# A change to a kernel

A Trainium2 kernel in Tile for eight cores. Each change is traced through the code before it is run; then its result is given, and at the end why.

## The inputs

From the reference program:

~~~python
D_MODEL = 1024
BATCH = 1
SEQ = 1024
DEPTH = 2
N_MIXERS = 2
N_A_LAYERS = (DEPTH + 1) // 2
N_B_LAYERS = DEPTH // 2
CHUNK = 128
GATE_WIDTH = D_MODEL
GATE_GROUPS = 8
GATE_GROUP_DIM = GATE_WIDTH // GATE_GROUPS
WINDOW_DILATIONS = ((128, 1), (512, 4), (2048, 16))
N_DIL_GROUPS = len(WINDOW_DILATIONS)
ATT_HEADS = 8
HEAD_DIM = 64
ATT_WIDTH = ATT_HEADS * HEAD_DIM
N_BUCKETS = 32
MAX_EXACT = N_BUCKETS // 2
REL_MAX_DISTANCE = max(w for w, _ in WINDOW_DILATIONS)
D_FF = 4 * D_MODEL
EPS = 1e-6
NEG_INF = -1e30
kernel_name = "interleaved_gmlp_dilated_attention_trunk"
_drawn_inputs = setup_float32
def setup_float32(seed: int = 0) -> dict:
    key = jax.random.key(0)
    ks = jax.random.split(key, 16)
    f32 = jnp.float32
    nrm = lambda k, shape, s: jax.random.normal(k, shape, f32) * s
    qkv_cols = 3 * N_DIL_GROUPS * ATT_HEADS * HEAD_DIM
    return {
        "x": jax.random.normal(ks[0], (BATCH, SEQ, D_MODEL), f32),
        "mix_norm_g": 1.0 + nrm(ks[1], (DEPTH, D_MODEL), 0.05),
        "mlp_norm_g": 1.0 + nrm(ks[2], (DEPTH, D_MODEL), 0.05),
        "final_norm_g": 1.0 + nrm(ks[3], (D_MODEL,), 0.05),
        "a_w_in": nrm(ks[4], (N_A_LAYERS, D_MODEL, 2 * GATE_WIDTH), D_MODEL ** -0.5),
        "a_ln_g": 1.0 + nrm(ks[5], (N_A_LAYERS, GATE_WIDTH), 0.05),
        "a_ln_b": nrm(ks[6], (N_A_LAYERS, GATE_WIDTH), 0.02),
        "a_w_s": nrm(ks[7], (N_A_LAYERS, GATE_GROUPS, CHUNK, CHUNK), CHUNK ** -0.5),
        "a_b_s": 1.0 + nrm(ks[8], (N_A_LAYERS, GATE_GROUPS, CHUNK), 0.1),
        "a_w_out": nrm(ks[9], (N_A_LAYERS, GATE_WIDTH, D_MODEL), GATE_WIDTH ** -0.5),
        "b_w_qkv": nrm(ks[10], (N_B_LAYERS, D_MODEL, qkv_cols), D_MODEL ** -0.5),
        "b_w_out": nrm(ks[11], (N_B_LAYERS, ATT_WIDTH, D_MODEL), ATT_WIDTH ** -0.5),
        "rel_bias": nrm(ks[12], (N_BUCKETS, N_DIL_GROUPS * ATT_HEADS), 0.5),
        "w_up": nrm(ks[13], (DEPTH, D_MODEL, D_FF), D_MODEL ** -0.5),
        "w_down": nrm(ks[14], (DEPTH, D_FF, D_MODEL), D_FF ** -0.5),
    }
def setup_float32(seed=0):
    import zlib
    import numpy as np
    out = dict(_drawn_inputs(seed))
    spreads = {}
    factors = {'a_ln_g': 2.7, 'a_ln_b': 6.621}
    for name, (base, spread) in spreads.items():
        noise = np.random.default_rng([zlib.crc32(name.encode()), seed]).standard_normal(out[name].shape)
        drawn = base * np.exp(spread * noise) if base else spread * noise
        out[name] = __import__('jax').numpy.asarray(drawn.astype(out[name].dtype))
    for name, factor in factors.items():
        out[name] = (out[name] * factor).astype(out[name].dtype)
    return out
def setup_inputs():
    return {k: jnp.asarray(v).astype(jnp.bfloat16) for k, v in setup_float32(0).items()}
~~~

## The kernel

This version passes the check below. Parts that the changes do not touch are left out, as marked.

~~~python
import contextlib
import math
import ml_dtypes
import numpy as np
from concourse import bass, mybir
from concourse.libnrt import PhysicalAddress
from concourse.kernels.custom_comms.operand import DstId, remote_transfer
BF = mybir.dt.bfloat16
F32 = mybir.dt.float32
I32 = mybir.dt.int32
ACTF = mybir.ActivationFunctionType
ALU = mybir.AluOpType
AX = mybir.AxisListType
POOL = mybir.EngineType.Pool
GROUP = [list(range(8))]
D = 1024
EPS = 1e-6
NEG = -1e30
L0 = L1 = L2 = 383
def input_shard_spec():
    pair = ("core_a", "core_b")
    return {
        "x": (None, pair, None),
        "a_ln_g": (None, "hbm"),
        "a_ln_b": (None, "hbm"),
        "a_w_s": (None, "hbm", None, None),
        "a_b_s": (None, "hbm", None),
        "a_w_out": (None, "hbm", None),
        "w_up": (None, None, "hbm"),
        "w_down": (None, "hbm", None),
    }
def _bucket(dist):
    dist = np.asarray(dist)
    nf = np.maximum(dist, 1).astype(np.float32)
    large = 16 + (np.log(nf / 16) / math.log(2048 / 16) * 16).astype(np.int32)
    return np.where(dist < 16, dist, np.minimum(large, 31))
def _consts():
# ... lines 38 to 49 left out
    def put(col, dist):
        hot[int(_bucket(np.array([dist]))[0]), col] = 1.0
        neg[0, col] = 0.0
# ... lines 53 to 55 left out
    for i in range(L1):
        d = 255 - i
        if 0 <= d <= 128:
            put(L0 + i, 4 * d)
        if d >= 0 and d % 4 == 0:
            put(L0 + L1 + i, 4 * d)
    b = ml_dtypes.bfloat16
    return c.reshape(128, 512).astype(b), hot.astype(b), neg.astype(b)
def kernel(tc, ins, outs):
    nc = tc.nc
    PE, DVE, ACT, SP, GP = nc.tensor, nc.vector, nc.scalar, nc.sync, nc.gpsimd
# ... lines 67 to 72 left out
    def dep(later, earlier):
        tc.add_manual_dep(
            later.ins,
            earlier.ins.name,
            mybir.DependencyInfo(mybir.DependencyClass.Sync, mybir.DependencyReason.DATA),
            reason="queue order",
        )
    def after(later, earlier):
        tc.add_manual_dep(
            later.ins,
            earlier.ins.name,
            mybir.DependencyInfo(mybir.DependencyClass.NoSync, mybir.DependencyReason.DATA),
            reason="engine order",
        )
    with contextlib.ExitStack() as st:
        cp = st.enter_context(tc.sbuf_pool(name="cp", bufs=1))
        wp = st.enter_context(tc.sbuf_pool(name="wp", bufs=20))
        dp = st.enter_context(tc.tile_pool(name="dp", bufs=1, space=bass.MemoryType.DRAM))
        ps = st.enter_context(tc.psum_pool(name="ps", bufs=4))
        pst = contextlib.ExitStack()
        pb_ = [pst.enter_context(tc.psum_pool(name="pac0", bufs=4))]
        cur = [cp]
        def sb(shape, dt, name, tag=None, bufs=None):
            return cur[0].tile(shape, dt, name=name, tag=tag or name, bufs=bufs)
        def keep(shape, dt, name, tag=None, bufs=None):
            return cp.tile(shape, dt, name=name, tag=tag or name, bufs=bufs)
        def mm(shape=(128, 512), dt=F32):
            return ps.tile(list(shape), dt, name="mm", tag="mm", bufs=4)
        def acc():
            return pb_[0].tile([128, 1024], F32, name="acc", tag="acc", bufs=2)
        def acs():
            return [pb_[0].tile([128, 512], F32, name="ac", tag="ac", bufs=4) for _ in range(2)]
        def tr(shape):
            return mm(shape, BF)
        ones = keep([128, 128], BF, "ones")
        DVE.memset(ones[:], 1.0)
        epsc = keep([128, 1], F32, "epsc")
        DVE.memset(epsc[:], EPS)
        zt = keep([128, 512], BF, "zt")
        DVE.memset(zt[:], 0.0)
        def fill(n):
            for _ in range(n):
                PE.matmul(mm()[:], zt[:, 0:128], zt[:], start=True, stop=True)
        warm = keep([128, 1], F32, "warm")
        ACT.activation(warm[:], epsc[:], ACTF.Sqrt)
        fill(10)
        q0p = keep([128, 8, 128], BF, "q0p")
        k0p = keep([128, 8, 128], BF, "k0p")
        qx = [[keep([128, 8, 128], BF, f"q{g}{ab}") for ab in "ab"] for g in (1, 2)]
# ... lines 122 to 130 left out
        ident, permA, permB, tril = (cpk[:, i, :] for i in range(4))
# ... lines 132 to 140 left out
        def piece(out, in_, depth=3):
            d = SP.dma_start(out=out, in_=in_)
            stream.append(d)
            if depth and len(stream) > depth:
                dep(d, stream[-1 - depth])
            return d
        def chunk(t, src, depth=3):
            n = t.shape[1] // 2
            a = piece(t[:, 0:n], src[:, 0:n], depth)
            piece(t[:, n : 2 * n], src[:, n : 2 * n], depth)
            return a
        wuv = ins["a_w_in"][0].rearrange("(kt p) f -> p kt f", p=128)
        wv = [wp.tile([128, 4, 512], BF, name="w", tag="w") for _ in range(2)]
        wu = [wp.tile([128, 4, 512], BF, name="w", tag="w") for _ in range(2)]
        for i in range(2):
            SP.dma_start(out=wv[i][:], in_=wuv[:, 4 * i : 4 * i + 4, bass.ds(par * 512 + 1024, 512)])
        for i in range(2):
            SP.dma_start(out=wu[i][:], in_=wuv[:, 4 * i : 4 * i + 4, bass.ds(par * 512, 512)])
        def bcast(t, row, n, eng):
            eng.dma_start(out=t[:], in_=bass.AP(row.tensor, row.offset, [[0, 128], [1, n]]))
        wsn = sb([128, 4, 128], BF, "wsn")
# ... lines 162 to 172 left out
        wo = [wp.tile([128, 2, 1024], BF, name="w", tag="w") for _ in range(2)]
        for i in range(2):
            chunk(wo[i], wo_d[:, 2 * i : 2 * i + 2, :])
        def load_up(layer):
            up_d = ins["w_up"][layer].rearrange("(kt p) f -> p kt f", p=128)
            up = [wp.tile([128, 8, 256], BF, name="w", tag="w") for _ in range(8)]
            first = None
            for c in range(8):
                a = chunk(up[c], up_d[:, :, 256 * c : 256 * c + 256])
                first = first or a
            return up, first
        def load_dn(layer):
            dn_d = ins["w_down"][layer].rearrange("(m p) n -> p m n", p=128)
            dn = [wp.tile([128, 2, 1024], BF, name="w", tag="w") for _ in range(8)]
            first = None
            for c in range(8):
                a = chunk(dn[c], dn_d[:, 2 * c : 2 * c + 2, :])
                first = first or a
            return dn, first
# ... lines 192 to 201 left out
        def small(n=1, name="sm"):
            uid[0] += 1
            return keep([128, n], F32, f"{name}{uid[0]}")
        def sumsq(src, p0, p1, out):
            n = src.shape[-1]
            ACT.activation(junk[p0:p1, 0:n], src, ACTF.Square, scale=1.0 / 32.0, accum_out=out)
        def rstd_act(ms, p0, p1):
            r = small()
            ACT.activation(r[p0:p1], ms, ACTF.Sqrt, bias=epsc[p0:p1])
            DVE.reciprocal(r[p0:p1], r[p0:p1])
            return r
        def rstd_dve(cols):
            n = len(cols)
            a, x, t = small(n), small(n), small(n)
            for i, m in enumerate(cols):
                DVE.tensor_scalar(a[:, i : i + 1], m, EPS, 256.0, ALU.add, ALU.mult)
            for i in range(n):
                DVE.tensor_scalar(x[:, i : i + 1].bitcast(I32), a[:, i : i + 1].bitcast(I32), -0.5, 0x5F3759DF, ALU.mult, ALU.add)
            for c in (3.0, 12.0):
                for i in range(n):
                    X, T = x[:, i : i + 1], t[:, i : i + 1]
                    DVE.scalar_tensor_tensor(T, X, a[:, i : i + 1], X, ALU.mult, ALU.mult)
                for i in range(n):
                    X, T = x[:, i : i + 1], t[:, i : i + 1]
                    DVE.scalar_tensor_tensor(X, T, c, X, ALU.subtract, ALU.mult)
            return x
        def pair_move(cc, sem, moves):
            for arm in tc.SwitchCoreId([POOL], n=128):
                pd = PhysicalAddress.from_phys(int(arm) ^ 1)
# ... lines 231 to 244 left out
        def pair_send(moves):
            dsts = [d for _, d in moves]
            with tc.collective(replica_groups=GROUP, shared_outs=dsts, sems=1, alternate_barrier_sems=True) as cc:
                pair_move(cc, cc.sems[0], moves)
                return cc.wait_inc(cc.sems[0], 16, acquire=dsts)
        def pair_send2(moves):
            dsts = [d for _, d in moves]
            with tc.collective(replica_groups=GROUP, shared_outs=dsts, sems=len(moves), alternate_barrier_sems=True) as cc:
                for i, m in enumerate(moves):
                    pair_move(cc, cc.sems[i], [m])
                for i, d in enumerate(dsts):
                    cc.wait_inc(cc.sems[i], 16, acquire=[d])
        def chip_send(dst, src, **kw):
            with tc.collective(replica_groups=GROUP, shared_outs=[dst], sems=1, alternate_barrier_sems=True) as cc:
                inc = cc.remote_dma_broadcast_einops(dst, src, remote_sem=cc.sems[0], **kw)
                return cc.wait_inc(cc.sems[0], inc, acquire=[dst])
        gT = keep([128, 32], F32, "gT")
        t = tr([128, 32])
        PE.transpose(t[:], gn[:], ident[0:32, 0:32])
        DVE.tensor_copy(gT[:], t[:])
        def gcol(which, half=None):
            c0 = 8 * which + (4 * half if half is not None else 0)
            n = 4 if half is not None else 8
            return gT[:, c0 : c0 + n].unsqueeze(2).broadcast_to([128, n, 128])
        def to_feat(src, which, half, dst):
            t = tr([128, 4, 128])
            for k in range(4):
                kt = 4 * half + k
                PE.transpose(t[:, k, :], src[:, 128 * kt : 128 * kt + 128], ident)
            return DVE.tensor_tensor(dst, t[:], gcol(which, half), ALU.mult)
# ... lines 275 to 283 left out
        pv = [mm(), mm()]
        def vproj(s, kts):
            for kt in kts:
                PE.matmul(pv[s][:], yta[:, s, kt, :], wv[kt // 4][:, kt % 4, :], start=kt == 0, stop=kt == 7)
# ... lines 288 to 324 left out
        def hs(nh):
            return slice(512 * nh, 512 * nh + 512)
# ... lines 327 to 330 left out
        for nh in range(2):
# ... lines 332 to 358 left out
        for nh in range(2):
# ... lines 360 to 363 left out
        for nh in range(2):
            for ct in range(4):
                PE.matmul(aown[nh][:], pt[0][:, ct, :], wo[ct // 2][:, ct % 2, hs(nh)], start=False, stop=ct == 3)
        def enter_mlp(a, base, layer):
            hT = [keep([128, 8, 128], BF, f"hT{o}_{layer}", f"hT{o}", 1) for o in range(2)]
            for nh in range(2):
                DVE.tensor_tensor(h16[:, hs(nh)], a[nh][:], base[nh], ALU.add)
                last = to_feat(h16, 2 + layer, nh, hT[0][:, 4 * nh : 4 * nh + 4])
            got = pair_send([(hT[0][:], hT[1][:])])
            if layer == 0:
                dep(fdn0, got)
            ss = small(2)
            for nh in range(2):
                after(DVE.tensor_tensor(h[:, hs(nh)], a[nh][:], base[nh], ALU.add), last)
                sumsq(h[:, hs(nh)], 0, 128, ss[:, nh : nh + 1])
            r2 = small()
            DVE.scalar_tensor_tensor(r2[:], ss[:, 0:1], EPS, ss[:, 1:2], ALU.add, ALU.add)
            DVE.reciprocal(r2[:], r2[:])
            if layer == 0:
                ACT.activation(warm[:], r2[:], ACTF.Exp, scale=0.0)
            return hT, r2
        def relu2(dst, p):
            rl = keep([128, 512], BF, "rl", "rl", 2)
            ACT.activation(rl[:], p, ACTF.Relu)
            DVE.tensor_tensor(dst, rl[:].rearrange("p (a b) -> p a b", b=dst.shape[-1]), rl[:].rearrange("p (a b) -> p a b", b=dst.shape[-1]), ALU.mult)
        hT, r2 = enter_mlp(aown, [q[:] for q in recv], 0)
        stA.close()
        cur[0] = st.enter_context(tc.sbuf_pool(name="pb", bufs=1))
        wq = sb([128, 8, 9, 64], BF, "wq")
        wq_d = ins["b_w_qkv"][0].rearrange("(kt p) (c h e) -> p kt c h e", p=128, c=9, h=8)
        for i, c in enumerate((0, 1, 3, 4, 2, 5, 6, 7, 8)):
            piece(wq[:, :, i, :], wq_d[:, :, c, bass.ds(pid, 1), :].rearrange("p k h e -> p k (h e)"))
        gfin = keep([128, D], BF, "gfin")
        bcast(gfin, ins["final_norm_g"][:], D, SP)
        bo = [wp.tile([128, 2, 1024], BF, name="w", tag="w") for _ in range(2)]
        bo_d = ins["b_w_out"][0].rearrange("(ct p) n -> p ct n", p=128)
        for i in range(2):
            chunk(bo[i], bo_d[:, 2 * i : 2 * i + 2, :])
        def bias_tables():
            LT = L0 + L1 + L2
            vec = sb([1, LT], BF, "vec")
            for i in range(3):
                o = L0 * i
                p = mm([1, 512])
                PE.matmul(p[:, 0:L0], rel[:, i : i + 1], hots[:, o : o + L0], start=True, stop=True)
                DVE.tensor_tensor(vec[:, o : o + L0], p[:, 0:L0], negs[:, o : o + L0], ALU.add)
            vecd = dp.tile([1, LT], BF, name="vecd")
            ACT.dma_start(out=vecd[:], in_=vec[:])
            bt0 = sb([128, 256], BF, "bt0")
            vd = vecd[:]
            ACT.dma_start(out=bt0[:], in_=bass.AP(vd.tensor, vd.offset, [[1, 128], [1, 256]]))
            bt12 = sb([128, 2, 352], BF, "bt12")
            for r4 in range(4):
                ACT.dma_start(out=bt12[32 * r4 : 32 * r4 + 32], in_=bass.AP(vd.tensor, vd.offset + L0, [[1, 32], [L1, 2], [1, 352]]))
            return bt0, bt12
        h1 = [keep([128, 16, 128], BF, f"h1_{o}_0", f"h1_{o}", 1) for o in range(2)]
        for o in range(2):
            if o == 1:
                bt0, bt12 = bias_tables()
            for m4 in range(4):
                p = mm([128, 4, 128])
                for mi in range(4):
                    m = 4 * m4 + mi
                    for kt in range(8):
                        PE.matmul(p[:, mi, :], up0[m // 2][:, kt, 128 * (m % 2) : 128 * (m % 2) + 128], hT[o][:, kt, :], start=kt == 0, stop=kt == 7)
                relu2(h1[o][:, 4 * m4 : 4 * m4 + 4, :], p[:].rearrange("p a b -> p (a b)"))
        def down(a, src, dn, nh, ms=range(16), cs=None):
            for m in ms:
                PE.matmul(a[:, 0 : (cs.stop - cs.start) if cs else 512], src[:, m, :], dn[m // 2][:, m % 2, cs or hs(nh)], start=m == 0, stop=m == 15)
# ... lines 433 to 438 left out
        for nh in range(2):
# ... lines 440 to 442 left out
        for nh in range(2):
            DVE.scalar_tensor_tensor(h[:, hs(nh)], rcv[nh][:], r2[:], h[:, hs(nh)], ALU.mult, ALU.add)
        aw = [pb_[0].tile([128, 512], F32, name="ac", tag="ac", bufs=4) for _ in range(4)]
        settle = []
        def leave0(q):
            cs = slice(256 * q, 256 * q + 256)
            DVE.scalar_tensor_tensor(h16[:, cs], aw[q][:, 0:256], r2[:], h[:, cs], ALU.mult, ALU.add)
            t = tr([128, 2, 128])
            for k in range(2):
                kt = 2 * q + k
                PE.transpose(t[:, k, :], h16[:, 128 * kt : 128 * kt + 128], ident)
            last = DVE.tensor_tensor(ysd[q][:], t[:], gT[:, 8 + 2 * q : 10 + 2 * q].unsqueeze(2).broadcast_to([128, 2, 128]), ALU.mult)
            incs.append(cc.remote_dma_broadcast_einops(evs[q], ysd[q][:].rearrange("p k t -> p (k t)"), remote_sem=cc.sems[q], repeat="R p f -> S p R f"))
            if q:
                cc.wait_inc(cc.sems[q - 1], incs[q - 1], acquire=[evs[q - 1]])
            after(DVE.scalar_tensor_tensor(h[:, cs], aw[q][:, 0:256], r2[:], h[:, cs], ALU.mult, ALU.add), last)
            sumsq(h[:, cs], 0, 128, sp2[:, q : q + 1])
        rrow = sb([2, 128], BF, "rrow")
        rall = sb([2, 8, 128], BF, "rall")
        evs = [ev[:, q].rearrange("p r k t -> p r (k t)") for q in range(4)]
        incs = []
        agx = contextlib.ExitStack()
        cc = agx.enter_context(tc.collective(replica_groups=GROUP, shared_outs=evs + [rall[:]], sems=5, alternate_barrier_sems=True))
        for q in range(4):
            cs = slice(256 * q, 256 * q + 256)
            down(aw[q], h1[0], dn0, None, range(0, 8), cs)
            if q:
                leave0(q - 1)
            down(aw[q], h1[0], dn0, None, range(8, 16), cs)
        leave0(3)
        ss = small()
        DVE.tensor_reduce(ss[:], sp2[:], AX.X, ALU.add)
        r = rstd_dve([ss[:]])
        rl2 = sb([128, 2], BF, "rl2")
        DVE.tensor_copy(rl2[:, 0:1], r[:])
        DVE.tensor_tensor(rl2[:, 1:2], r[:], rl2[:, 0:1], ALU.subtract)
        p = mm([2, 128])
        rowm = PE.matmul(p[:], rl2[:], ident, start=True, stop=True)
        ACT.copy(rrow[:], p[:])
        incs.append(cc.remote_dma_broadcast_einops(rall[:], rrow[:], remote_sem=cc.sems[4], repeat="R p f -> S p R f"))
        cc.wait_inc(cc.sems[3], incs[3], acquire=[evs[3]])
        cc.wait_inc(cc.sems[4], incs[4], acquire=[rall[:]])
        agx.close()
        pst.close()
        pb_[0] = pst.enter_context(tc.psum_pool(name="pac1", bufs=2))
        qka = [acc(), acc()]
        qa = [t_[:, 0:512] for t_ in qka]
        ka = [t_[:, 512:1024] for t_ in qka]
        qk2 = [mm(), mm()]
        def toks(kt, b0, b1):
            return ev[:, kt // 2, b0:b1, kt % 2, :]
        def proj(out, w0, nh, kts):
            first = None
            for kt in kts:
                m = PE.matmul(out, wq[:, kt, w0 : w0 + 2, :], toks(kt, 4 * nh, 4 * nh + 4), start=kt == 0, stop=kt == 7)
                first = first or m
            return first
        def proj3(nh, kts):
            first = proj(qa[nh], 0, nh, kts)
            proj(ka[nh], 2, nh, kts)
            proj(qk2[nh][:], 4, nh, kts)
            return first
        for q in range(2):
            for nh in range(2):
                first = proj3(nh, range(2 * q, 2 * q + 2))
        after(rowm, first)
        proj3(0, range(4, 8))
        Rb = sb([128, 8, 128], F32, "Rb")
        rtok = sb([128, 8], F32, "rtok")
        for nh in range(2):
            p = mm([128, 4, 128])
            rm = PE.matmul(p[:], ones[0:2], rall[:, 4 * nh : 4 * nh + 4, :], start=True, stop=True)
            rcp = ACT.copy(Rb[:, 4 * nh : 4 * nh + 4], p[:])
        after(proj3(1, range(4, 8)), rm)
        p = mm([128, 8])
        for b in range(8):
            PE.matmul(p[:, b : b + 1], rall[:, b, :], ones[0:2, 0:1], start=True, stop=True)
        ACT.copy(rtok[:], p[:])
        kx = [sb([128, 2, 8, 32], BF, f"k{g}") for g in (1, 2)]
        def v4(ap):
            return ap.rearrange("p (b r k) -> p b r k", b=4, r=4)
        def evac_q(src, p0, nh, g):
            bs = slice(4 * nh, 4 * nh + 4)
            for r4 in range(4):
                o0 = 64 * (r4 % 2)
                DVE.scalar_tensor_tensor(
                    qx[g][r4 // 2][o0 : o0 + 64, bs, 32 * r4 : 32 * r4 + 32],
                    v4(src)[:, :, r4, :],
                    0.125,
                    Rb[p0 : p0 + 64, bs, 32 * r4 : 32 * r4 + 32],
                    ALU.mult,
                    ALU.mult,
                )
        def evac_k(src, nh, g):
            bs = slice(4 * nh, 4 * nh + 4)
            rv = Rb[64:128, bs, :].rearrange("p b (ab r k) -> p r ab b k", ab=2, r=2)
            sv = src.rearrange("p (b ab r k) -> p r ab b k", b=4, ab=2, r=2)
            for r2_ in range(2):
                DVE.tensor_tensor(kx[g][64 * r2_ : 64 * r2_ + 64, :, bs, :], sv[:, r2_], rv[:, r2_], ALU.mult)
        v0 = sb([128, 8, 64], BF, "v0")
        v12 = sb([128, 4, 2, 2, 64], BF, "v12")
        def evac_qk(nh):
            bs = slice(4 * nh, 4 * nh + 4)
            DVE.scalar_tensor_tensor(q0p[0:64, bs, :], qa[nh][0:64].rearrange("p (b t) -> p b t", b=4), 0.125, Rb[0:64, bs, :], ALU.mult, ALU.mult)
            evac_q(qa[nh][64:128], 64, nh, 0)
            DVE.tensor_tensor(k0p[0:64, bs, :], ka[nh][0:64].rearrange("p (b t) -> p b t", b=4), Rb[0:64, bs, :], ALU.mult)
            evac_k(ka[nh][64:128], nh, 0)
            evac_q(qk2[nh][0:64], 0, nh, 1)
            evac_k(qk2[nh][64:128], nh, 1)
        def values(nh):
            bs = slice(4 * nh, 4 * nh + 4)
            p = mm([128, 4, 128])
            for kt in range(8):
                PE.matmul(p[:], wq[:, kt, 7:9, :], toks(kt, 4 * nh, 4 * nh + 4), start=kt == 0, stop=kt == 7)
            vt = sb([128, 4, 4, 32], BF, "vt", "vt", 2)
            DVE.tensor_tensor(vt[:].rearrange("p r c k -> p c r k"), p[:].rearrange("p c (r k) -> p c r k", r=4), Rb[:, bs, :].rearrange("p c (r k) -> p c r k", r=4), ALU.mult)
            p = mm([128, 4, 64])
            for b in range(4):
                for kt in range(8):
                    PE.matmul(p[:, b, :], toks(kt, 4 * nh + b, 4 * nh + b + 1).rearrange("p b t -> p (b t)"), wq[:, kt, 6, :], start=kt == 0, stop=kt == 7)
            t = tr([128, 4, 128])
            for r4 in range(4):
                PE.transpose(t[:, r4, :], vt[:, r4].rearrange("p c k -> p (c k)"), ident)
            ACT.copy(v12[:, :, nh].rearrange("p r g d -> p r (g d)"), t[:])
            DVE.tensor_tensor(v0[:, bs], p[:], rtok[:, bs].unsqueeze(2).broadcast_to([128, 4, 64]), ALU.mult)
        osb = sb([128, 8, 64], BF, "osb")
        def block(b):
            n = b + 1
            w0 = 256 if b else 128
            nb = 4 if n <= 4 else 8
            nk = 32 * nb
            s0, s1 = 256 - w0, 256 + 2 * nk
            sp = acc()
            j0 = 256 - 32 * n
            g0, g1, g2 = sp[:, s0:256], sp[:, 256 : 256 + nk], sp[:, 256 + nk : s1]
            b0 = bt0[:, 256 - w0 : 256].rearrange("p (b kk r) -> p b r kk", kk=32, r=4)
            PE.matmul(g0, permA, b0, start=True, stop=False)
            if nk == 128:
                PE.matmul(sp[:, 256:s1], permB, bt12[:, :, j0 : j0 + nk], start=False, stop=False)
            else:
                PE.matmul(g1, permB, bt12[:, 0, j0 : j0 + nk], start=False, stop=False)
                PE.matmul(g2, permB, bt12[:, 1, j0 : j0 + nk], start=True, stop=False)
            kb = b - 1 if b else 0
            PE.matmul(g0, q0p[:, b, :], k0p[:, kb : b + 1, :], start=False, stop=False)
            last1 = nk == 128
            for gi, go in enumerate((g1, g2)):
                for ab in range(2):
                    PE.matmul(go, qx[gi][ab][:, b, :], kx[gi][:, ab, 0:nb, :], start=False, stop=ab == 1 and (gi == 1 or nk == 256))
            nm = sb([128, 1], F32, "nm", "nm", 3)
            DVE.tensor_reduce(nm[:], sp[:, s0:s1], AX.X, ALU.max, negate=True)
            pr = sb([128, 768], BF, "pr", "pr", 3)
            den = sb([128, 1], F32, "den", "den", 3)
            wid = s1 - s0
            ACT.activation(pr[:, 0:wid], sp[:, s0:s1], ACTF.Exp, bias=nm[:], accum_out=den[:])
            rden = sb([128, 1], F32, "rden", "rden", 3)
            DVE.reciprocal(rden[:], den[:])
            nt = wid // 128
            t = tr([128, nt, 128])
            for i in range(nt):
                PE.transpose(t[:, i, :], pr[:, 128 * i : 128 * i + 128], ident)
            ptt = sb([128, 6, 128], BF, "ptt", "ptt", 3)
            nv = nt // 2
            DVE.tensor_copy(ptt[:, 0:nv], t[:, 0:nv])
            ACT.copy(ptt[:, nv:nt], t[:, nv:nt])
            op = mm([128, 4, 64])
            tiles = [v0[:, j, :].unsqueeze(1).broadcast_to([128, 4, 64]) for j in range(kb, b + 1)]
            tiles += [v12[:, :, m, g, :] for g in range(2) for m in range(nb // 4)]
            for i, rhs in enumerate(tiles):
                PE.matmul(op[:], ptt[:, i, :], rhs, start=i == 0, stop=i == nt - 1)
            for r4 in range(4):
                rs = slice(32 * r4, 32 * r4 + 32)
                if r4 % 2:
                    ACT.mul(osb[rs, b, :], op[rs, r4, :], rden[rs])
                else:
                    DVE.tensor_scalar(osb[rs, b, :], op[rs, r4, :], rden[rs], None, ALU.mult)
            return rden
        evac_qk(0)
        values(0)
        block(1)
        evac_qk(1)
        block(2)
        block(3)
        values(1)
        for b in (4, 5, 6, 7):
            block(b)
        rden = block(0)
        ACT.activation(warm[:], rden[:], ACTF.Sqrt)
        fill(10)
        oall = sb([128, 8, 64], BF, "oall")
        a2a = chip_send(oall[:], osb[:], rearrange="R p S f -> S p R f")
        t = tr([128, 4, 128])
        for ct in range(4):
            PE.transpose(t[:, ct, :], oall[:, 2 * ct : 2 * ct + 2, :].rearrange("p a b -> p (a b)"), ident)
        ot = sb([128, 4, 128], BF, "ot")
        DVE.tensor_copy(ot[:], t[:])
        pst.close()
        pb_[0] = st.enter_context(tc.psum_pool(name="pac2", bufs=4))
        a = acs()
        for nh in range(2):
            for ct in range(4):
                PE.matmul(a[nh][:], ot[:, ct, :], bo[ct // 2][:, ct % 2, hs(nh)], start=ct == 0, stop=ct == 3)
        up1, f1 = load_up(1)
        dn1, f2 = load_dn(1)
        dep(f1, rcp)
        hT, r2 = enter_mlp(a, [h[:, hs(nh)] for nh in range(2)], 1)
        h1 = [keep([128, 16, 128], BF, f"h1_{e}_1", f"h1_{e}", 1) for e in range(2)]
        fin = sb([128, 2, 8, 512], BF, "fin", "ev", 1)
        ov = outs[0][0].rearrange("(R kk r) (c d) -> r c kk R d", kk=32, r=4, c=2)
        for e in range(2):
            cs = slice(64 * e, 64 * e + 64)
            for o in (0, 1):
                c0 = 64 * o if e == 0 else 64 * (1 - o)
                for m8 in range(2):
                    p = mm([128, 8, 64])
                    for mi in range(8):
                        m = 8 * m8 + mi
                        for kt in range(8):
                            PE.matmul(p[:, mi, :], up1[m // 2][:, kt, 128 * (m % 2) : 128 * (m % 2) + 128], hT[o][:, kt, cs], start=kt == 0, stop=kt == 7)
                    relu2(h1[e][:, 8 * m8 : 8 * m8 + 8, c0 : c0 + 64], p[:].rearrange("p a b -> p (a b)"))
            (p0, p1), (o0, o1) = ((0, 64), (64, 128)) if e == 0 else ((64, 128), (0, 64))
            a = acs()
            hy = keep([128, D], F32, f"hy{e}", "hy", 1)
            cuts = [slice(0, 512), slice(512, 768), slice(768, 1024)]
            sq = small(3)
            a = a + [mm()]
            for i, cs in enumerate(cuts):
                n = cs.stop - cs.start
                snd = keep([128, 512], BF, f"snd1{e}{i}", f"snd{i % 2}", 2)
                rcv = keep([128, 512], BF, f"rcv1{e}{i}", f"rcv{i % 2}", 2)
                down(a[i], h1[e], dn1, None, cs=cs)
                ACT.copy(snd[o0:o1, 0:n], a[i][o0:o1, 0:n])
                pair_send([(snd[o0:o1, 0:n], rcv[p0:p1, 0:n])])
                H = h[p0:p1, cs]
                DVE.scalar_tensor_tensor(H, a[i][p0:p1, 0:n], r2[p0:p1], H, ALU.mult, ALU.add)
                DVE.scalar_tensor_tensor(H, rcv[p0:p1, 0:n], r2[p0:p1], H, ALU.mult, ALU.add)
                sumsq(H, p0, p1, sq[p0:p1, i : i + 1])
# ... lines 679 to 686 left out
            with tc.collective(replica_groups=GROUP, shared_outs=[fin[q, c] for q, c in parts], sems=4, alternate_barrier_sems=True) as cc:
                incs = [cc.remote_dma_broadcast_einops(fin[q, c], y[q, hs(c)], remote_sem=cc.sems[i], repeat="R p f -> S p R f") for i, (q, c) in enumerate(parts)]
                for i, (q, c) in enumerate(parts):
                    cc.wait_inc(cc.sems[i], incs[i], acquire=[fin[q, c]])
            for i, (q, c) in enumerate(parts):
                (SP, ACT)[i % 2].dma_start(out=ov[2 * e + i % 2, c], in_=fin[q, c])
~~~

## The check

Each version is built for the chip and then run in the instruction-level simulator with its race detector on. The run must end, and the outputs must be finite and agree with the reference within bounds. A version can fail by a data race, a semaphore race, a deadlock, NaN or inf, wrong values, a read of memory that it has not written, or a refusal by the build. The simulator fills memory that was never written with NaN and refuses most reads of bytes that still belong to an earlier tile. Tile gives a tile its slot at its first write; tiles of one tag take their slots in the order in which the code first writes them, while other ready work may be reordered; a deadlock over slots is found when the kernel is built.

## Change 1, to the kernel above

~~~diff
--- before.py
+++ after.py
@@ -84,6 +84,18 @@
             mybir.DependencyInfo(mybir.DependencyClass.NoSync, mybir.DependencyReason.DATA),
             reason="engine order",
         )
+    class InOrder:
+        def __init__(self, eng):
+            self.eng, self.prev = eng, None
+        def __getattr__(self, name):
+            call = getattr(self.eng, name)
+            def issue(*args, **kw):
+                i = call(*args, **kw)
+                if self.prev is not None:
+                    after(i, self.prev)
+                self.prev = i
+                return i
+            return issue
     with contextlib.ExitStack() as st:
         cp = st.enter_context(tc.sbuf_pool(name="cp", bufs=1))
         wp = st.enter_context(tc.sbuf_pool(name="wp", bufs=20))
@@ -395,10 +407,6 @@
             piece(wq[:, :, i, :], wq_d[:, :, c, bass.ds(pid, 1), :].rearrange("p k h e -> p k (h e)"))
         gfin = keep([128, D], BF, "gfin")
         bcast(gfin, ins["final_norm_g"][:], D, SP)
-        bo = [wp.tile([128, 2, 1024], BF, name="w", tag="w") for _ in range(2)]
-        bo_d = ins["b_w_out"][0].rearrange("(ct p) n -> p ct n", p=128)
-        for i in range(2):
-            chunk(bo[i], bo_d[:, 2 * i : 2 * i + 2, :])
         def bias_tables():
             LT = L0 + L1 + L2
             vec = sb([1, LT], BF, "vec")
@@ -473,177 +481,234 @@
         ss = small()
         DVE.tensor_reduce(ss[:], sp2[:], AX.X, ALU.add)
         r = rstd_dve([ss[:]])
-        rl2 = sb([128, 2], BF, "rl2")
-        DVE.tensor_copy(rl2[:, 0:1], r[:])
-        DVE.tensor_tensor(rl2[:, 1:2], r[:], rl2[:, 0:1], ALU.subtract)
-        p = mm([2, 128])
-        rowm = PE.matmul(p[:], rl2[:], ident, start=True, stop=True)
-        ACT.copy(rrow[:], p[:])
-        incs.append(cc.remote_dma_broadcast_einops(rall[:], rrow[:], remote_sem=cc.sems[4], repeat="R p f -> S p R f"))
-        cc.wait_inc(cc.sems[3], incs[3], acquire=[evs[3]])
-        cc.wait_inc(cc.sems[4], incs[4], acquire=[rall[:]])
-        agx.close()
+        P, V, A = InOrder(PE), InOrder(DVE), InOrder(ACT)
         pst.close()
-        pb_[0] = pst.enter_context(tc.psum_pool(name="pac1", bufs=2))
+        pb_[0] = pst.enter_context(tc.psum_pool(name="pac1", bufs=2, reuse_waits="tile"))
         qka = [acc(), acc()]
         qa = [t_[:, 0:512] for t_ in qka]
         ka = [t_[:, 512:1024] for t_ in qka]
         qk2 = [mm(), mm()]
         def toks(kt, b0, b1):
             return ev[:, kt // 2, b0:b1, kt % 2, :]
-        def proj(out, w0, nh, kts):
-            first = None
-            for kt in kts:
-                m = PE.matmul(out, wq[:, kt, w0 : w0 + 2, :], toks(kt, 4 * nh, 4 * nh + 4), start=kt == 0, stop=kt == 7)
-                first = first or m
-            return first
-        def proj3(nh, kts):
-            first = proj(qa[nh], 0, nh, kts)
-            proj(ka[nh], 2, nh, kts)
-            proj(qk2[nh][:], 4, nh, kts)
-            return first
-        for q in range(2):
-            for nh in range(2):
-                first = proj3(nh, range(2 * q, 2 * q + 2))
-        after(rowm, first)
-        proj3(0, range(4, 8))
-        Rb = sb([128, 8, 128], F32, "Rb")
+        def proj3(nh, q):
+            for out, w0 in ((qa[nh], 0), (ka[nh], 2), (qk2[nh][:], 4)):
+                for kt in (2 * q, 2 * q + 1):
+                    P.matmul(out, wq[:, kt, w0 : w0 + 2, :], toks(kt, 4 * nh, 4 * nh + 4), start=kt == 0, stop=kt == 7)
+        proj3(0, 0)
+        proj3(1, 0)
+        rl2 = sb([128, 2], BF, "rl2")
+        DVE.tensor_copy(rl2[:, 0:1], r[:])
+        DVE.tensor_tensor(rl2[:, 1:2], r[:], rl2[:, 0:1], ALU.subtract)
+        p = mm([2, 128])
+        P.matmul(p[:], rl2[:], ident, start=True, stop=True)
+        ACT.copy(rrow[:], p[:])
+        incs.append(cc.remote_dma_broadcast_einops(rall[:], rrow[:], remote_sem=cc.sems[4], repeat="R p f -> S p R f"))
+        cc.wait_inc(cc.sems[3], incs[3], acquire=[evs[3]])
+        cc.wait_inc(cc.sems[4], incs[4], acquire=[rall[:]])
+        agx.close()
+        Rb = [sb([128, 4, 128], F32, f"Rb{nh}") for nh in range(2)]
         rtok = sb([128, 8], F32, "rtok")
-        for nh in range(2):
+        qsc = sb([128, 1], F32, "qsc")
+        GP.memset(qsc[0:64], 0.125)
+        GP.memset(qsc[64:128], 1.0)
+        kx = [sb([128, 2, 8, 32], BF, f"k{g}") for g in (1, 2)]
+        v0 = [sb([128, 4, 64], BF, f"v0{nh}") for nh in range(2)]
+        v12 = [sb([128, 4, 2, 64], BF, f"v12{nh}") for nh in range(2)]
+        osb = sb([128, 8, 64], BF, "osb")
+        def scale_rows(nh):
             p = mm([128, 4, 128])
-            rm = PE.matmul(p[:], ones[0:2], rall[:, 4 * nh : 4 * nh + 4, :], start=True, stop=True)
-            rcp = ACT.copy(Rb[:, 4 * nh : 4 * nh + 4], p[:])
-        after(proj3(1, range(4, 8)), rm)
-        p = mm([128, 8])
-        for b in range(8):
-            PE.matmul(p[:, b : b + 1], rall[:, b, :], ones[0:2, 0:1], start=True, stop=True)
-        ACT.copy(rtok[:], p[:])
-        kx = [sb([128, 2, 8, 32], BF, f"k{g}") for g in (1, 2)]
+            P.matmul(p[:], ones[0:2], rall[:, 4 * nh : 4 * nh + 4, :], start=True, stop=True)
+            return A.copy(Rb[nh][:], p[:])
         def v4(ap):
             return ap.rearrange("p (b r k) -> p b r k", b=4, r=4)
-        def evac_q(src, p0, nh, g):
+        def put_q(src, p0, nh, g, mul):
             bs = slice(4 * nh, 4 * nh + 4)
             for r4 in range(4):
                 o0 = 64 * (r4 % 2)
-                DVE.scalar_tensor_tensor(
-                    qx[g][r4 // 2][o0 : o0 + 64, bs, 32 * r4 : 32 * r4 + 32],
-                    v4(src)[:, :, r4, :],
-                    0.125,
-                    Rb[p0 : p0 + 64, bs, 32 * r4 : 32 * r4 + 32],
-                    ALU.mult,
-                    ALU.mult,
-                )
-        def evac_k(src, nh, g):
+                mul(qx[g][r4 // 2][o0 : o0 + 64, bs, 32 * r4 : 32 * r4 + 32], v4(src)[:, :, r4, :], Rb[nh][p0 : p0 + 64, :, 32 * r4 : 32 * r4 + 32])
+        def put_k(src, nh, g, eng):
             bs = slice(4 * nh, 4 * nh + 4)
-            rv = Rb[64:128, bs, :].rearrange("p b (ab r k) -> p r ab b k", ab=2, r=2)
+            rv = Rb[nh][64:128].rearrange("p b (ab r k) -> p r ab b k", ab=2, r=2)
             sv = src.rearrange("p (b ab r k) -> p r ab b k", b=4, ab=2, r=2)
             for r2_ in range(2):
-                DVE.tensor_tensor(kx[g][64 * r2_ : 64 * r2_ + 64, :, bs, :], sv[:, r2_], rv[:, r2_], ALU.mult)
-        v0 = sb([128, 8, 64], BF, "v0")
-        v12 = sb([128, 4, 2, 2, 64], BF, "v12")
-        def evac_qk(nh):
+                eng.tensor_tensor(kx[g][64 * r2_ : 64 * r2_ + 64, :, bs, :], sv[:, r2_], rv[:, r2_], ALU.mult)
+        def put_qk(nh):
             bs = slice(4 * nh, 4 * nh + 4)
-            DVE.scalar_tensor_tensor(q0p[0:64, bs, :], qa[nh][0:64].rearrange("p (b t) -> p b t", b=4), 0.125, Rb[0:64, bs, :], ALU.mult, ALU.mult)
-            evac_q(qa[nh][64:128], 64, nh, 0)
-            DVE.tensor_tensor(k0p[0:64, bs, :], ka[nh][0:64].rearrange("p (b t) -> p b t", b=4), Rb[0:64, bs, :], ALU.mult)
-            evac_k(ka[nh][64:128], nh, 0)
-            evac_q(qk2[nh][0:64], 0, nh, 1)
-            evac_k(qk2[nh][64:128], nh, 1)
-        def values(nh):
-            bs = slice(4 * nh, 4 * nh + 4)
+            raw = sb([128, 512], F32, "raw", "raw", 1)
+            A.mul(raw[:], qk2[nh][:], qsc[:])
+            put_k(raw[64:128], nh, 1, GP)
+            put_q(raw[0:64], 0, nh, 1, lambda o, a, b: GP.tensor_tensor(o, a, b, ALU.mult))
+            put_k(ka[nh][64:128], nh, 0, V)
+            put_q(qa[nh][64:128], 64, nh, 0, lambda o, a, b: V.scalar_tensor_tensor(o, a, 0.125, b, ALU.mult, ALU.mult))
+            V.tensor_tensor(k0p[0:64, bs, :], ka[nh][0:64].rearrange("p (b t) -> p b t", b=4), Rb[nh][0:64], ALU.mult)
+            V.scalar_tensor_tensor(q0p[0:64, bs, :], qa[nh][0:64].rearrange("p (b t) -> p b t", b=4), 0.125, Rb[nh][0:64], ALU.mult, ALU.mult)
+        def val_feat(nh):
             p = mm([128, 4, 128])
             for kt in range(8):
-                PE.matmul(p[:], wq[:, kt, 7:9, :], toks(kt, 4 * nh, 4 * nh + 4), start=kt == 0, stop=kt == 7)
+                P.matmul(p[:], wq[:, kt, 7:9, :], toks(kt, 4 * nh, 4 * nh + 4), start=kt == 0, stop=kt == 7)
+            return p
+        def val_feat_out(nh, p):
             vt = sb([128, 4, 4, 32], BF, "vt", "vt", 2)
-            DVE.tensor_tensor(vt[:].rearrange("p r c k -> p c r k"), p[:].rearrange("p c (r k) -> p c r k", r=4), Rb[:, bs, :].rearrange("p c (r k) -> p c r k", r=4), ALU.mult)
+            V.tensor_tensor(vt[:].rearrange("p r c k -> p c r k"), p[:].rearrange("p c (r k) -> p c r k", r=4), Rb[nh][:].rearrange("p c (r k) -> p c r k", r=4), ALU.mult)
+            return vt
+        def val_tok(nh):
             p = mm([128, 4, 64])
             for b in range(4):
                 for kt in range(8):
-                    PE.matmul(p[:, b, :], toks(kt, 4 * nh + b, 4 * nh + b + 1).rearrange("p b t -> p (b t)"), wq[:, kt, 6, :], start=kt == 0, stop=kt == 7)
+                    P.matmul(p[:, b, :], toks(kt, 4 * nh + b, 4 * nh + b + 1).rearrange("p b t -> p (b t)"), wq[:, kt, 6, :], start=kt == 0, stop=kt == 7)
+            return p
+        def val_tok_out(nh, p):
+            V.tensor_tensor(v0[nh][:], p[:], rtok[:, 4 * nh : 4 * nh + 4].unsqueeze(2).broadcast_to([128, 4, 64]), ALU.mult)
+        def val_turn(nh, vt):
             t = tr([128, 4, 128])
             for r4 in range(4):
-                PE.transpose(t[:, r4, :], vt[:, r4].rearrange("p c k -> p (c k)"), ident)
-            ACT.copy(v12[:, :, nh].rearrange("p r g d -> p r (g d)"), t[:])
-            DVE.tensor_tensor(v0[:, bs], p[:], rtok[:, bs].unsqueeze(2).broadcast_to([128, 4, 64]), ALU.mult)
-        osb = sb([128, 8, 64], BF, "osb")
-        def block(b):
-            n = b + 1
+                P.transpose(t[:, r4, :], vt[:, r4].rearrange("p c k -> p (c k)"), ident)
+            A.copy(v12[nh][:].rearrange("p r g d -> p r (g d)"), t[:])
+        pr, rden, ptA, ptB, spx = {}, {}, {}, {}, {}
+        def dims(b):
             w0 = 256 if b else 128
-            nb = 4 if n <= 4 else 8
-            nk = 32 * nb
-            s0, s1 = 256 - w0, 256 + 2 * nk
-            sp = acc()
-            j0 = 256 - 32 * n
+            nb = 4 if b < 4 else 8
+            return w0, nb, 32 * nb, 256 - w0, 256 + 64 * nb
+        def S(b):
+            w0, nb, nk, s0, s1 = dims(b)
+            spx[b] = sp = acc()
+            j0 = 256 - 32 * (b + 1)
             g0, g1, g2 = sp[:, s0:256], sp[:, 256 : 256 + nk], sp[:, 256 + nk : s1]
             b0 = bt0[:, 256 - w0 : 256].rearrange("p (b kk r) -> p b r kk", kk=32, r=4)
-            PE.matmul(g0, permA, b0, start=True, stop=False)
+            P.matmul(g0, permA, b0, start=True, stop=False)
             if nk == 128:
-                PE.matmul(sp[:, 256:s1], permB, bt12[:, :, j0 : j0 + nk], start=False, stop=False)
+                P.matmul(sp[:, 256:s1], permB, bt12[:, :, j0 : j0 + nk], start=False, stop=False)
             else:
-                PE.matmul(g1, permB, bt12[:, 0, j0 : j0 + nk], start=False, stop=False)
-                PE.matmul(g2, permB, bt12[:, 1, j0 : j0 + nk], start=True, stop=False)
+                P.matmul(g1, permB, bt12[:, 0, j0 : j0 + nk], start=False, stop=False)
+                P.matmul(g2, permB, bt12[:, 1, j0 : j0 + nk], start=True, stop=False)
             kb = b - 1 if b else 0
-            PE.matmul(g0, q0p[:, b, :], k0p[:, kb : b + 1, :], start=False, stop=False)
-            last1 = nk == 128
+            P.matmul(g0, q0p[:, b, :], k0p[:, kb : b + 1, :], start=False, stop=False)
             for gi, go in enumerate((g1, g2)):
                 for ab in range(2):
-                    PE.matmul(go, qx[gi][ab][:, b, :], kx[gi][:, ab, 0:nb, :], start=False, stop=ab == 1 and (gi == 1 or nk == 256))
-            nm = sb([128, 1], F32, "nm", "nm", 3)
-            DVE.tensor_reduce(nm[:], sp[:, s0:s1], AX.X, ALU.max, negate=True)
-            pr = sb([128, 768], BF, "pr", "pr", 3)
+                    P.matmul(go, qx[gi][ab][:, b, :], kx[gi][:, ab, 0:nb, :], start=False, stop=ab == 1 and (gi == 1 or nk == 256))
+        nms = {}
+        def top(b):
+            w0, nb, nk, s0, s1 = dims(b)
+            nms[b] = sb([128, 1], F32, "nm", "nm", 3)
+            V.tensor_reduce(nms[b][:], spx[b][:, s0:s1], AX.X, ALU.max, negate=True)
+        def ex(b):
+            w0, nb, nk, s0, s1 = dims(b)
+            pr[b] = sb([128, 768], BF, "pr", "pr", 3)
             den = sb([128, 1], F32, "den", "den", 3)
-            wid = s1 - s0
-            ACT.activation(pr[:, 0:wid], sp[:, s0:s1], ACTF.Exp, bias=nm[:], accum_out=den[:])
-            rden = sb([128, 1], F32, "rden", "rden", 3)
-            DVE.reciprocal(rden[:], den[:])
-            nt = wid // 128
+            A.activation(pr[b][:, 0 : s1 - s0], spx[b][:, s0:s1], ACTF.Exp, bias=nms[b][:], accum_out=den[:])
+            rden[b] = sb([128, 1], F32, "rden", "rden", 3)
+            return den
+        def T(b, den):
+            w0, nb, nk, s0, s1 = dims(b)
+            nt = (s1 - s0) // 128
+            nv = nt // 2
             t = tr([128, nt, 128])
             for i in range(nt):
-                PE.transpose(t[:, i, :], pr[:, 128 * i : 128 * i + 128], ident)
-            ptt = sb([128, 6, 128], BF, "ptt", "ptt", 3)
+                P.transpose(t[:, i, :], pr[b][:, 128 * i : 128 * i + 128], ident)
+            ptA[b] = sb([128, 3, 128], BF, "ptA", "ptA", 2)
+            ptB[b] = sb([128, 3, 128], BF, "ptB", "ptB", 2)
+            V.tensor_copy(ptA[b][:, 0:nv], t[:, 0:nv])
+            A.copy(ptB[b][:, 0 : nt - nv], t[:, nv:nt])
+            V.reciprocal(rden[b][:], den[:])
+        def PV(b):
+            w0, nb, nk, s0, s1 = dims(b)
+            nt = (s1 - s0) // 128
             nv = nt // 2
-            DVE.tensor_copy(ptt[:, 0:nv], t[:, 0:nv])
-            ACT.copy(ptt[:, nv:nt], t[:, nv:nt])
-            op = mm([128, 4, 64])
-            tiles = [v0[:, j, :].unsqueeze(1).broadcast_to([128, 4, 64]) for j in range(kb, b + 1)]
-            tiles += [v12[:, :, m, g, :] for g in range(2) for m in range(nb // 4)]
-            for i, rhs in enumerate(tiles):
-                PE.matmul(op[:], ptt[:, i, :], rhs, start=i == 0, stop=i == nt - 1)
-            for r4 in range(4):
-                rs = slice(32 * r4, 32 * r4 + 32)
-                if r4 % 2:
-                    ACT.mul(osb[rs, b, :], op[rs, r4, :], rden[rs])
-                else:
-                    DVE.tensor_scalar(osb[rs, b, :], op[rs, r4, :], rden[rs], None, ALU.mult)
-            return rden
-        evac_qk(0)
-        values(0)
-        block(1)
-        evac_qk(1)
-        block(2)
-        block(3)
-        values(1)
-        for b in (4, 5, 6, 7):
-            block(b)
-        rden = block(0)
-        ACT.activation(warm[:], rden[:], ACTF.Sqrt)
-        fill(10)
+            lhs = [ptA[b][:, i, :] for i in range(nv)] + [ptB[b][:, i, :] for i in range(nt - nv)]
+            op = mm([128, 64])
+            n0 = w0 // 128
+            v0t = [v0[j // 4][:, j % 4, :] for j in range(b + 1 - n0, b + 1)]
+            if n0 == 2:
+                parts = list(zip(lhs[0:2], v0t))
+            else:
+                parts = [(ident, zt[:, 0:64]), (lhs[0], v0t[0])]
+            P.matmul(op[:], *parts[0], start=True, stop=False)
+            gm = [(g, m) for g in range(2) for m in range(nb // 4)]
+            for i, (g, m) in enumerate(gm):
+                for r4 in range(4):
+                    rs = slice(32 * r4, 32 * r4 + 32)
+                    P.matmul(op[rs], lhs[n0 + i][:, rs], v12[m][:, r4, g, :], start=False, stop=False)
+            P.matmul(op[:], *parts[1], start=False, stop=True)
+            V.tensor_scalar(osb[:, b, :], op[:], rden[b][:], None, ALU.mult)
+        proj3(0, 1)
+        proj3(0, 2)
+        rcp = scale_rows(0)
+        p = mm([128, 8])
+        for b in range(8):
+            P.matmul(p[:, b : b + 1], rall[:, b, :], ones[0:2, 0:1], start=True, stop=True)
+        A.copy(rtok[:], p[:])
+        scale_rows(1)
+        proj3(0, 3)
+        put_qk(0)
+        vf = val_feat(0)
+        vtok = val_tok(0)
+        vt = val_feat_out(0, vf)
+        val_tok_out(0, vtok)
+        S(1)
+        top(1)
+        e1 = ex(1)
+        val_turn(0, vt)
+        proj3(1, 1)
+        T(1, e1)
+        S(2)
+        top(2)
+        e2 = ex(2)
+        proj3(1, 2)
+        PV(1)
+        T(2, e2)
+        S(3)
+        top(3)
+        e3 = ex(3)
+        proj3(1, 3)
+        PV(2)
+        put_qk(1)
+        vf = val_feat(1)
+        T(3, e3)
+        vt = val_feat_out(1, vf)
+        vtok = val_tok(1)
+        val_tok_out(1, vtok)
+        PV(3)
+        den = {}
+        S(4)
+        top(4)
+        den[4] = ex(4)
+        S(5)
+        val_turn(1, vt)
+        top(5)
+        seq = [4, 5, 6, 7, 0]
+        for i, b in enumerate(seq):
+            T(b, den[b])
+            if i + 1 < 5:
+                den[seq[i + 1]] = ex(seq[i + 1])
+            if i + 2 < 5:
+                S(seq[i + 2])
+                top(seq[i + 2])
+            PV(b)
+        bo = [wp.tile([128, 2, 1024], BF, name="w", tag="w") for _ in range(2)]
+        bo_d = ins["b_w_out"][0].rearrange("(ct p) n -> p ct n", p=128)
+        fbo = None
+        for i in range(2):
+            f = chunk(bo[i], bo_d[:, 2 * i : 2 * i + 2, :])
+            fbo = fbo or f
+        dep(fbo, rcp)
+        up1, f1 = load_up(1)
+        dn1, f2 = load_dn(1)
+        A.activation(warm[:], den[0][:], ACTF.Sqrt)
+        for _ in range(10):
+            P.matmul(mm()[:], zt[:, 0:128], zt[:], start=True, stop=True)
         oall = sb([128, 8, 64], BF, "oall")
         a2a = chip_send(oall[:], osb[:], rearrange="R p S f -> S p R f")
         t = tr([128, 4, 128])
         for ct in range(4):
-            PE.transpose(t[:, ct, :], oall[:, 2 * ct : 2 * ct + 2, :].rearrange("p a b -> p (a b)"), ident)
+            P.transpose(t[:, ct, :], oall[:, 2 * ct : 2 * ct + 2, :].rearrange("p a b -> p (a b)"), ident)
         ot = sb([128, 4, 128], BF, "ot")
         DVE.tensor_copy(ot[:], t[:])
         pst.close()
-        pb_[0] = st.enter_context(tc.psum_pool(name="pac2", bufs=4))
+        pb_[0] = st.enter_context(tc.psum_pool(name="pac2", bufs=4, reuse_waits="tile"))
         a = acs()
         for nh in range(2):
             for ct in range(4):
                 PE.matmul(a[nh][:], ot[:, ct, :], bo[ct // 2][:, ct % 2, hs(nh)], start=ct == 0, stop=ct == 3)
-        up1, f1 = load_up(1)
-        dn1, f2 = load_dn(1)
-        dep(f1, rcp)
         hT, r2 = enter_mlp(a, [h[:, hs(nh)] for nh in range(2)], 1)
         h1 = [keep([128, 16, 128], BF, f"h1_{e}_1", f"h1_{e}", 1) for e in range(2)]
         fin = sb([128, 2, 8, 512], BF, "fin", "ev", 1)
~~~

### Trace

1. Hunks in order.
 - `InOrder` wraps an engine and chains each call to the one before by `after` (NoSync).
 - The `bo` tiles (tag "w") and their loads move from before `bias_tables` to after the attention loop.
 - `pst.close()` and the pac1 pool (`reuse_waits="tile"`) move before `agx.close()`; `proj3` is split by quarter, and two quarter-0 calls precede the `rl2` row.
 - `Rb`, `v0`, `v12` become per-half tiles; `qsc` and `raw` are new; group-1 q/k scaling moves to GP.
 - `block` splits into `S`, `top`, `ex`, `T`, `PV`; `ptt` becomes `ptA`/`ptB` with 2 buffers; `op` shrinks to [128, 64], written by column slices.
 - The `up1`/`dn1` loads move earlier; `warm` reads `den[0]`; pac2 gets `reuse_waits`.

2. Early projections. Does `proj3(0, 0)` read `ev` before it arrives? It uses kt 0 and 1, so `ev[:, 0]`. `leave0(1)` already ran `cc.wait_inc(cc.sems[q - 1], ..., acquire=[evs[q - 1]])` for quarter 0. Quarter 3 is first read by `proj3(0, 3)`, after the moved wait on `cc.sems[3]`. The row send waits on PE only behind quarter-0 matmuls, whose data no core derives from the row, so no cross-core cycle forms. Semaphores 0 to 4 keep one increment and one wait each.

3. PSUM space. ps has 4 banks, and pac1 has two `acc` tiles of 4096 bytes, which is 4 banks: 8 in all. The `aw` readers all stand in `leave0`, before the pool change. What `reuse_waits` does inside the builder cannot be read from the code; its name points to waits per old tile, and each old `aw` tile has recorded readers.

4. `acc` slots. Both start with `qka`. `S(1)` needs one: `qka[0]` is last read by `put_qk(0)`, earlier in the code. `S(2)` comes while `qka[1]` is still accumulating in `proj3(1, 2)`. Does it deadlock? `sp` of block 1 is last read by `ex(1)`, earlier on ACT, so a free slot exists without `qka[1]`; slots come from a free pool. `S(3)` follows `ex(2)`. `S(4)` and `S(5)` follow `ex(3)` and `put_qk(1)`. In the loop, `S(6)` follows `ex(4)`, `S(7)` follows `ex(5)`, `S(0)` follows `ex(6)`. Every release precedes its request in code order.

5. `mm` slots, 4. `qk2` holds two; the row, `scale_rows(0)`, the rtok tile and `scale_rows(1)` pass through the other two, each evacuated by an earlier-written ACT copy. After `A.mul(raw[:], qk2[nh][:], qsc[:])` three are free: `vf` and `vtok` take two, and both are drained by V before `top(1)`. Later `vf` of half 1 and `t` of `T(3)` coexist, with `qk2[1]` already released. The chains on P, V and A follow code order, and each cross-engine producer is also earlier, so the chains close no cycle.

6. Operands on GP. `raw`, `Rb` and `qx`/`kx` are all SBUF; the Trainium skill's PSUM page bars GpSimd from PSUM, and `A.mul` moves the data out first. Both inputs share a start (0 or 64). The output may start 64 partitions away, as with `qx[g][r4 // 2][64:128]` fed from `raw[0:64]`. Is that legal on GP? The skill does not settle it: its GPSIMD page says each core works on its native partitions for `tensor_tensor`, but prints no rule on differing starts. This remains a residual risk. Values: rows 0 to 63 carry 0.125 from `qsc`, rows 64 to 127 carry 1.0, so q and k get the old factors. Rewriting `raw` (one buffer) waits for GP's reads as a tracked WAR. No GP instruction reads another GP output here.

7. Causal reads per block. Blocks 1 to 3 use `kx[gi][:, ab, 0:4, :]` and `q0p`/`k0p` columns below 4, written by `put_qk(0)`; `put_qk(1)` writes 4 to 7 before `S(4)`. `PV(1)` needs `v0[0]` and `v12[0]`, written by `val_tok_out(0, ...)` and `val_turn(0, vt)`. `PV(4)` needs `v12[1]` from `val_turn(1, vt)`, before the loop.

8. Tile indices in `PV`. b=1: width 512, nt=4, nv=2; `lhs` 0 and 1 are window, 2 and 3 the two groups. b=4: width 768, nt=6, nv=3; `gm` gives (0,0), (0,1), (1,0), (1,1) on `lhs` 2 to 5, the old order. b=0: width 384, nt=3, nv=1, so `ptA` holds 1 and `ptB` 2; n0=1 and the groups use `lhs` 1 and 2. Written tiles match reads.

9. Accumulation into `op`. The opening matmul has `start=True` on all 128 partitions and 64 columns, setting the bits in all four quadrants. `P.matmul(op[rs], lhs[n0 + i][:, rs], v12[m][:, r4, g, :], start=False, ...)` then adds into one quadrant. For b=0 the opener is `(ident, zt[:, 0:64])`, a zero product, so nothing is lost. The sum for partitions `rs` uses r4's values, exactly what `op[rs, r4, :]` selected before. Are starts 32, 64 and 96 legal? The skill's TensorE page lists column tiles at 0/32/64/96 for outputs of 32 partitions. Different row tiles of one tiling mode would collide in one bank and quadrant, but all of these contract 128 rows from partition 0 and differ only by column tile.

10. Small rings. `nm`, `den`, `pr` and `rden` have 3 buffers, with at most two blocks outstanding. `ptA`/`ptB` have 2: `T(b + 1)` may overlap `PV(b)`, no more. V writes `rden` in `T`, before `PV` reads it. `T` has V and ACT reading one bank, which Tile serialises within a tile.

11. Weight tiles. The order in tag "w" remains `bo`, `up1`, `dn1`: 2+8+8=18 of 20. Their slots come from projection, up and down weights used before attention. `dep(fbo, rcp)` waits on an ACT copy that needs no later SP load. `bo` is written before its matmuls. SBUF growth is small: `raw` adds 2048 bytes, while 4608 of `ptt` become 3072.

12. Names. `up1`, `dn1`, `bo` and `oall` exist where read; `den[0]` is set by the loop at i=3. `InOrder` needs each call to return an instruction, as `after` already assumes for DVE.

13. No fault is met. The riskiest new access is the quadrant-wise accumulation into `op[rs]`, closed by the full-height `P.matmul(op[:], *parts[0], start=True, stop=False)`. Remaining doubt lies in builder rules for GP partition offsets, starts at 96 and `reuse_waits`. The forecast is a pass.

Verdict before the run: it passes the check (chance of passing: 72 in 100).

### Result

The version passed the check.

## Why change 1 passed

A near version failed with a data race:

~~~text
concourse.bass_interp.WorkerRaceCondition: Worker process crashed during simulation: 1 (exit code 1), 2 (exit code 1), 3 (exit code 1), 4 (exit code 1), 5 (exit code 1), 6 (exit code 1), 7 (exit code 1), 8 (exit code 1)
[cut]
~~~

From that version to this one:

~~~diff
--- before.py
+++ after.py
@@ -622,5 +622,5 @@
                 parts = list(zip(lhs[0:2], v0t))
             else:
-                parts = [(lhs[0][64 * i : 64 * i + 64], v0t[0][64 * i : 64 * i + 64]) for i in range(2)]
+                parts = [(ident, zt[:, 0:64]), (lhs[0], v0t[0])]
             P.matmul(op[:], *parts[0], start=True, stop=False)
             gm = [(g, m) for g in range(2) for m in range(nb // 4)]
~~~

The easiest place to break is `op` in `PV(0)`. Block 0 has a single window tile, yet `PV` needs one matmul to open the bank and one to close it around the group matmuls.

The near version made the pair by cutting the contraction. `lhs[0][64 * i : 64 * i + 64]` gives one matmul on rows 0 to 63 and one on rows 64 to 127, both into `op[:]`, with eight group matmuls of 128 rows between them. The Trainium skill's PSUM page says that different row tiles may not access one PSUM bank at the same time and that software must order them. Tile gives two TensorE instructions queue order only, which does not suffice across row tiles of one tiling mode in one bank and quadrant.

The run ended in `WorkerRaceCondition` in all eight workers. The printed part names no pair, so the two half-height writes are the likely pair.

The passing line `parts = [(ident, zt[:, 0:64]), (lhs[0], v0t[0])]` contracts all 128 rows both times. The opener, with `start=True`, writes zero and sets the written bits in every quadrant. The `op[rs]` matmuls differ only in column tile, so queue order is enough. The kernel before the change also contracted full rows into `op`.

The trace in hindsight. The forecast was right. Step 9 decided it: it noted that different row tiles of one tiling mode would collide in one bank and quadrant, and that every matmul into `op` contracts 128 rows from partition 0.

Step 4 is false where it says `S(2)` comes "while `qka[1]` is still accumulating in `proj3(1, 2)`": `S(2)` is written after `proj3(1, 1)` and before `proj3(1, 2)`. Its slot argument, through `ex(1)`, still holds.

Step 13 is false where it says that the accumulation into `op[rs]` is "closed by" the matmul with `*parts[0]`: that matmul has `start=True` and opens the group, as step 9 says, and `P.matmul(op[:], *parts[1], start=False, stop=True)` closes it. Step 1 is also wrong that `op` is written by column slices: `op[rs]` is a slice of partitions, and the column slice is the one taken of `lhs[n0 + i]`.

Steps 3 and 13 left `reuse_waits` to a reading of its name, and step 6 left GP's differing input and output starts open. The pass settles that the build and the simulator accept these, and the column start at 96; a chip was not run.

To carry over. When a matmul accumulating into a shared PSUM bank is split, check which rows each part contracts over: parts on different row tiles need more than queue order, while full-row matmuls that differ only in column tile do not.
